# Second-layer (MLA) attention re-pipelined across head pairs: attend deferred by one pair, output moved to the transpose banks, new per-engine loops

A Trainium2 kernel in raw Bass, reviewed for correctness before it was run.

## The reference

~~~python
import math
import jax, jax.numpy as jnp
from jax import lax
import numpy as np
D_MODEL = 1024
BATCH = 1
SEQ = 512
DEPTH = 2
N_MIXERS = 2
N_FOX = (DEPTH + 1) // 2
N_MLA = DEPTH // 2
FOX_HEADS = 16
FOX_HEAD_DIM = D_MODEL // FOX_HEADS
MLA_HEADS = 16
MLA_NOPE_DIM = D_MODEL // MLA_HEADS
MLA_ROPE_DIM = MLA_NOPE_DIM // 2
MLA_V_DIM = D_MODEL // MLA_HEADS
MLA_Q_RANK = D_MODEL // 4
MLA_KV_RANK = D_MODEL // 8
D_FF = 4 * D_MODEL
Q_BLOCK = 128
ROPE_THETA = 10000.0
NORM_EPS = 1e-6
N_MOD = 6
kernel_name = "hybrid_fox_mla_adaln_trunk"
def rms_norm(x, g):
    x32 = x.astype(jnp.float32)
    y = x32 * lax.rsqrt(jnp.mean(x32 * x32, axis=-1, keepdims=True) + NORM_EPS)
    return y.astype(x.dtype) * g
def causal_block_attention(logits_fn, v):
    S = v.shape[1]
    outs = []
    for qb in range(S // Q_BLOCK):
        q0, q1 = qb * Q_BLOCK, (qb + 1) * Q_BLOCK
        logits = logits_fn(q0, q1)
        allowed = jnp.arange(q1)[None, :] <= jnp.arange(q0, q1)[:, None]
        logits = jnp.where(allowed, logits, -jnp.inf)
        p = jax.nn.softmax(logits, axis=-1).astype(v.dtype)
        outs.append(jnp.einsum('bhqk,bkhd->bqhd', p, v[:, :q1]))
    return jnp.concatenate(outs, axis=1)
def rope_cos_sin(positions, dim):
    inv_freq = ROPE_THETA ** (-jnp.arange(0, dim, 2, dtype=jnp.float32) / dim)
    ang = positions.astype(jnp.float32)[..., None] * inv_freq
    return jnp.cos(ang), jnp.sin(ang)
def apply_rope(x, cos, sin):
    half = x.shape[-1] // 2
    x1, x2 = x[..., :half], x[..., half:]
    cos = cos.astype(x.dtype)
    sin = sin.astype(x.dtype)
    return jnp.concatenate([x1 * cos - x2 * sin, x2 * cos + x1 * sin], axis=-1)
def fox_mixer(h, w_in, b_f, w_out):
    B, S, _ = h.shape
    proj = h @ w_in
    q = proj[..., :D_MODEL].reshape(B, S, FOX_HEADS, FOX_HEAD_DIM)
    k = proj[..., D_MODEL:2 * D_MODEL].reshape(B, S, FOX_HEADS, FOX_HEAD_DIM)
    v = proj[..., 2 * D_MODEL:3 * D_MODEL].reshape(B, S, FOX_HEADS, FOX_HEAD_DIM)
    log_f = jax.nn.log_sigmoid((proj[..., 3 * D_MODEL:] + b_f).astype(jnp.float32))
    F = jnp.cumsum(log_f, axis=1).transpose(0, 2, 1)
    scale = FOX_HEAD_DIM ** -0.5
    def logits_fn(q0, q1):
        s = jnp.einsum('bqhd,bkhd->bhqk', q[:, q0:q1], k[:, :q1],
                       preferred_element_type=jnp.float32)
        return s * scale + (F[:, :, q0:q1, None] - F[:, :, None, :q1])
    o = causal_block_attention(logits_fn, v)
    return o.reshape(B, S, D_MODEL) @ w_out
def mla_mixer(h, cos, sin, w_dq, q_norm_g, w_uq, w_dkv, kv_norm_g, w_ukv, w_out):
    B, S, _ = h.shape
    cq = rms_norm(h @ w_dq, q_norm_g)
    q = (cq @ w_uq).reshape(B, S, MLA_HEADS, MLA_NOPE_DIM + MLA_ROPE_DIM)
    q_nope = q[..., :MLA_NOPE_DIM]
    q_rope = apply_rope(q[..., MLA_NOPE_DIM:], cos[:, :, None, :], sin[:, :, None, :])
    dkv = h @ w_dkv
    ckv = rms_norm(dkv[..., :MLA_KV_RANK], kv_norm_g)
    k_rope = apply_rope(dkv[..., MLA_KV_RANK:], cos, sin)
    kv = (ckv @ w_ukv).reshape(B, S, MLA_HEADS, MLA_NOPE_DIM + MLA_V_DIM)
    k_nope = kv[..., :MLA_NOPE_DIM]
    v = kv[..., MLA_NOPE_DIM:]
    scale = (MLA_NOPE_DIM + MLA_ROPE_DIM) ** -0.5
    def logits_fn(q0, q1):
        s = jnp.einsum('bqhd,bkhd->bhqk', q_nope[:, q0:q1], k_nope[:, :q1],
                       preferred_element_type=jnp.float32)
        s = s + jnp.einsum('bqhd,bkd->bhqk', q_rope[:, q0:q1], k_rope[:, :q1],
                           preferred_element_type=jnp.float32)
        return s * scale
    o = causal_block_attention(logits_fn, v)
    return o.reshape(B, S, MLA_HEADS * MLA_V_DIM) @ w_out
def sq_relu_mlp(h, w1, w2):
    a = jax.nn.relu(h @ w1)
    return (a * a) @ w2
def setup_inputs(seed: int = 0) -> dict:
    key = jax.random.key(seed)
    ks = iter(jax.random.split(key, 32))
    D = D_MODEL
    def nrm(shape, fan_in, mult=1.0):
        return jax.random.normal(next(ks), shape, jnp.float32) * (mult * fan_in ** -0.5)
    def gain(shape):
        return 1.0 + 0.02 * jax.random.normal(next(ks), shape, jnp.float32)
    x = jax.random.normal(next(ks), (BATCH, SEQ, D), jnp.float32)
    c = jax.random.normal(next(ks), (BATCH, D), jnp.float32)
    offs = jax.random.randint(next(ks), (BATCH, 1), 0, 4096, dtype=jnp.int32)
    positions = (jnp.arange(SEQ, dtype=jnp.int32)[None, :] + offs).astype(jnp.int32)
    return {
        "x": x,
        "c": c,
        "positions": positions,
        "ada_w": nrm((DEPTH, D, N_MOD * D), D),
        "ada_b": 0.02 * jax.random.normal(next(ks), (DEPTH, N_MOD * D), jnp.float32),
        "norm_mix_g": gain((DEPTH, D)),
        "norm_mlp_g": gain((DEPTH, D)),
        "fox_w_in": nrm((N_FOX, D, 3 * D + FOX_HEADS), D),
        "fox_b_f": jax.random.uniform(next(ks), (N_FOX, FOX_HEADS), jnp.float32, 2.0, 6.0),
        "fox_w_out": nrm((N_FOX, D, D), D),
        "mla_w_dq": nrm((N_MLA, D, MLA_Q_RANK), D),
        "mla_q_norm_g": gain((N_MLA, MLA_Q_RANK)),
        "mla_w_uq": nrm((N_MLA, MLA_Q_RANK, MLA_HEADS * (MLA_NOPE_DIM + MLA_ROPE_DIM)), MLA_Q_RANK),
        "mla_w_dkv": nrm((N_MLA, D, MLA_KV_RANK + MLA_ROPE_DIM), D),
        "mla_kv_norm_g": gain((N_MLA, MLA_KV_RANK)),
        "mla_w_ukv": nrm((N_MLA, MLA_KV_RANK, MLA_HEADS * (MLA_NOPE_DIM + MLA_V_DIM)), MLA_KV_RANK),
        "mla_w_out": nrm((N_MLA, MLA_HEADS * MLA_V_DIM, D), MLA_HEADS * MLA_V_DIM),
        "mlp_w1": nrm((DEPTH, D, D_FF), D),
        "mlp_w2": nrm((DEPTH, D_FF, D), D_FF),
        "final_norm_g": gain((D,)),
    }
def reference(x, c, positions, ada_w, ada_b, norm_mix_g, norm_mlp_g,
              fox_w_in, fox_b_f, fox_w_out,
              mla_w_dq, mla_q_norm_g, mla_w_uq, mla_w_dkv, mla_kv_norm_g, mla_w_ukv, mla_w_out,
              mlp_w1, mlp_w2, final_norm_g):
    cos, sin = rope_cos_sin(positions, MLA_ROPE_DIM)
    c_act = jax.nn.silu(c)
    for i in range(DEPTH):
        mod = (c_act @ ada_w[i] + ada_b[i])[:, None, :]
        sh_m, sc_m, g_m, sh_f, sc_f, g_f = jnp.split(mod, N_MOD, axis=-1)
        h = rms_norm(x, norm_mix_g[i]) * (1 + sc_m) + sh_m
        j = i // N_MIXERS
        if i % N_MIXERS == 0:
            y = fox_mixer(h, fox_w_in[j], fox_b_f[j], fox_w_out[j])
        else:
            y = mla_mixer(h, cos, sin, mla_w_dq[j], mla_q_norm_g[j], mla_w_uq[j],
                          mla_w_dkv[j], mla_kv_norm_g[j], mla_w_ukv[j], mla_w_out[j])
        x = x + g_m * y
        h = rms_norm(x, norm_mlp_g[i]) * (1 + sc_f) + sh_f
        x = x + g_f * sq_relu_mlp(h, mlp_w1[i], mlp_w2[i])
    return rms_norm(x, final_norm_g)
_drawn_inputs = setup_inputs
def setup_inputs(seed=0):
    import zlib
    import numpy as np
    out = dict(_drawn_inputs(seed))
    spreads = {}
    factors = {'norm_mix_g': 5.379,
     'norm_mlp_g': 2.74,
     'mla_q_norm_g': 8.0,
     'mla_kv_norm_g': 8.0,
     'final_norm_g': 2.887}
    for name, (base, spread) in spreads.items():
        noise = np.random.default_rng([zlib.crc32(name.encode()), seed]).standard_normal(out[name].shape)
        drawn = base * np.exp(spread * noise) if base else spread * noise
        out[name] = __import__('jax').numpy.asarray(drawn.astype(out[name].dtype))
    for name, factor in factors.items():
        out[name] = (out[name] * factor).astype(out[name].dtype)
    return out
~~~

## The kernel before

This version passed the check below.

Parts that the change does not touch are left out, as marked.

~~~python
import math
from contextlib import ExitStack
import concourse.bass as bass
from concourse import mybir
F32 = mybir.dt.float32
F32R = mybir.dt.float32r
BF16 = mybir.dt.bfloat16
I32 = mybir.dt.int32
ALU = mybir.AluOpType
ACT = mybir.ActivationFunctionType
AXX = mybir.AxisListType.X
P = 128
T = 512
D = 1024
C = D // P
TB = T // P
HEADS = 16
HD = D // HEADS
ROPE = HD // 2
PAIRS = HEADS // 2
QR, KVR = D // 4, D // 8
DFF = 4 * D
GROUPS = DFF // (C * P)
UW = 256
UNIT = C * UW
HALF = UNIT // 2
ADA_UNITS = 2 * 6 * D // UW
ADA_START = 8
EPS = 1e-6
NEG = -1e30
INV_2PI = 1 / (2 * math.pi)
ROUND = 1.5 * 2.0 ** 23
TWO_PI_PARTS = (6.28125, 0.0019340515136718750, 1.2556659146e-06)
FOX_SCALE = HD ** -0.5
MLA_SCALE = (HD + ROPE) ** -0.5
MLA_K = HD + ROPE
F_AT = 96
PTS = 384
PTH = PTS * 3 + T
U_V = 0
U_QK = U_V + 4
U_FOUT = U_QK + PAIRS
U_MLP = (U_FOUT + 4, U_FOUT + 4 + 32 + 4 + PAIRS + 4)
U_DKV = U_MLP[0] + 32
U_DQ, U_MV, U_QROPE = U_DKV + 1, U_DKV + 2, U_DKV + 3
U_MQK = U_DKV + 4
U_MOUT = U_MQK + PAIRS
N_UNITS = U_MLP[1] + 32
MQK_W = 3 * P
D_V = 0
D_FOUT = 16
D_MLP = (D_FOUT + C, D_FOUT + C + 64 + 4 + 8 + 4 + C)
D_DKV = D_MLP[0] + 64
D_DQ, D_MV, D_QROPE = D_DKV + 2, D_DKV + 4, D_DKV + 12
D_MOUT = D_DKV + 16
RING = 4
TD_FOUT = 16
TD_MLP = (TD_FOUT + C, TD_FOUT + C + 32 + 16 + C)
TD_DKV = TD_MLP[0] + 32
TD_MOUT = TD_DKV + 16
ADA_ORDER = [(layer, w) for layer in range(2) for w in ("sc_m", "sh_m", "g_m", "sh_f", "sc_f", "g_f")]
ADA_EARLY = 16
ADA_GP = (1, 4, 8, 10, 12, 14)
ADA_STEPS = (8, 7)
ADA_SLOT = (0, 1, 2, 3, 4, 5, 6, 0, 3, 4, 5, 6, 0, 3, 4, 5)
# ... lines 66 to 68 left out
CV_C = 0
CV_ADAB = CV_C + C
CV_GMIX = CV_ADAB + 2 * ADA_UNITS
CV_GMLP = CV_GMIX + 2 * C
CV_GFIN = CV_GMLP + 2 * C
CV_GQ = CV_GFIN + C
CV_GKV = CV_GQ + 2
CV_BF = CV_GKV + 1
CV_N = CV_BF + 1
CC_ID = 0
CC_MASK = CC_ID + P
CC_FREQ = CC_MASK + P
CC_EPS = CC_FREQ + 1
CC_SIGN = CC_EPS + 1
CC_N = CC_SIGN + 1
def trunk(nc, xt, pos, cvec, cconst, ada, w_v, w_qk, w_f, w_fout, w_dkv, w_dq, w_mv, w_qrope, w_mqk, w_mout, w_mlp, f_dram, yt):
    ctx = ExitStack()
    with ctx:
        def sb(name, shape, dt):
            return ctx.enter_context(nc.sbuf_tensor(name, shape, dt))
        def sem(name):
            return ctx.enter_context(nc.semaphore(name))
# ... lines 91 to 118 left out
        ps = [ctx.enter_context(nc.psum_tensor(f"ps{i}", [P, T], F32)) for i in range(8)]
        S_BANK = [[ps[0], ps[1]], [ps[2], ps[3]]]
        T_BANK = [ps[4], ps[5]]
        PQ, PK = ps[6], ps[7]
# ... lines 123 to 273 left out
        def _(pool):
            nc.gpsimd.memset(ones[:], 1.0).then_inc(s_ones, 1)
            for s in range(2):
                pool.wait_ge(s_ones, 1)
                if s:
                    pool.wait_ge(s_zero, 1)
                nc.gpsimd.memset(qb[s][HD:HD + 2, :].bitcast(F32), 1.0).then_inc(s_zero, 1)
            def waits(*pairs):
                for sem, count in pairs:
                    pool.wait_ge(sem, count)
                pool.sem_inc(s_passed, 1)
            def ada_sum(a, idx, par, buf, arrived):
                acc = adaacc[:, 2 + par, :]
                step = 7 * idx
                if not (isinstance(idx, int) and idx < 2):
                    waits((s_adamm, a - 1))
                for hf in range(2):
                    waits(arrived(hf), (s_astep[1], step))
                    w = buf[:, hf * HALF:(hf + 1) * HALF]
                    wk = w.rearrange("p (k n) -> p k n", k=C // 2)
                    c = cact[:, hf * C // 2:(hf + 1) * C // 2].unsqueeze(2).to_broadcast([P, C // 2, UW])
                    nc.gpsimd.tensor_tensor(wk, wk, c, ALU.mult).then_inc(s_astep[1], 1)
                    waits((s_astep[1], step + 1))
                    nc.gpsimd.tensor_tensor(w[:, 0:HALF // 2], w[:, 0:HALF // 2], w[:, HALF // 2:HALF], ALU.add).then_inc(s_astep[1], 1)
                    waits((s_astep[1], step + 2))
                    out = w[:, 0:UW] if hf else acc
                    nc.gpsimd.tensor_tensor(out, w[:, 0:UW], w[:, UW:2 * UW], ALU.add).then_inc(s_astep[1], 1)
                    step = step + 3
                waits((s_astep[1], step))
                nc.gpsimd.tensor_tensor(acc, acc, w[:, 0:UW], ALU.add).then_inc(s_astep[1], 1)
            def pair_rows(layer, i, r, more, u, n):
                gp = PAIRS * layer + 2 * i + r
                def norm(st):
                    for s in range(2):
                        pr = prob[st % 2][s][:, 0:P * (st + 1)]
                        k = 2 * st + s
                        if st == 0 and s == 0:
                            before = (s_vlo, gp + 1)
                        elif st == 2 and s == 0 and more:
                            before = (s_wlo, 2 * u + 2)
                        else:
                            before = (s_norm, 8 * gp + k)
                        waits((s_rinv, 4 * gp + st + 1), before)
                        nc.gpsimd.tensor_scalar(pr, pr, rinv[:, st % 2, s:s + 1], 1.0, ALU.mult, ALU.mult).then_inc(s_norm, 1)
                waits((s_vhi, gp + 1), (s_norm, 8 * gp))
                nc.gpsimd.tensor_tensor(vs_lo[:], v_tok[:, :, bass.ds(P * (2 * i + r), P)], vs_hi[:].bitcast(F32), ALU.subtract).then_inc(s_vlo, 1)
                norm(0)
                norm(1)
                if more:
                    slot = r
                    for hf in range(2):
                        a, b = hf * (n // 2), (hf + 1) * (n // 2)
                        waits((s_whi, 2 * u + hf + 1), (s_wlo, 2 * u + 1) if hf else (s_norm, 8 * gp + 4))
                        nc.gpsimd.tensor_tensor(w_lo[:, slot, a:b], w_raw[:, a:b], w_hi[:, slot, a:b].bitcast(F32), ALU.subtract).then_inc(s_wlo, 1)
                norm(2)
                norm(3)
            pool.wait_ge(s_zero, 2)
            pool.wait_ge(s_cact, 3)
            for a in ADA_GP:
                idx, slot = ada_own(a)[1], ADA_SLOT[a]
                uses = 16 * sum(ADA_SLOT[b] == slot for b in range(a + 1))
                ada_sum(a, idx, idx % 2, ada_slots[slot], lambda hf: (s_ast[slot], uses))
            for layer, u0, n, then in ((0, U_QK, UNIT, U_FOUT), (1, U_MQK, MQK_W, U_MOUT)):
                waits((s_astep[1], 7 * (6 + 24 * layer)))
                with pool.Fori(0, 3) as i:
                    for r in range(2):
# ... lines 340 to 342 left out
                if layer == 0:
                    waits((s_norm, 8 * PAIRS))
                    with pool.Fori(0, GROUPS) as g:
                        for k in range(6):
# ... lines 347 to 349 left out
        def _(act):
            def split_hi(u, n=UNIT, used=None):
                if used is not None:
                    act.wait_ge(*used)
                for hf in range(2):
                    a, b = hf * (n // 2), (hf + 1) * (n // 2)
                    act.wait_ge(s_win[hf], 16 * u + 16)
                    nc.scalar.activation(w_hi[:, slot_of[0], a:b], w_raw[:, a:b], ACT.Copy).then_inc(s_whi, 1)
                slot_of[0] ^= 1
            slot_of = [0]
            def rstd(out, width, k):
# ... lines 361 to 363 left out
                act.wait_ge(s_ss, k + 1)
                nc.scalar.activation(out, T_BANK[1][:], ACT.Ln, bias=cc[:, CC_EPS:CC_EPS + 1], scale=1.0 / width).then_inc(s_ln, 1)
                act.wait_ge(s_ln, k + 1)
                nc.scalar.activation(out, out, ACT.Exp, scale=-0.5).then_inc(s_rstd, 1)
# ... lines 368 to 383 left out
            act.wait_ge(s_fin, 16)
            nc.scalar.activation(wf_hi[:, :, :].rearrange("p c h -> p (c h)"), wf_raw[:], ACT.Copy).then_inc(s_wf, 1)
            split_hi(0)
            rstd(sc[:, 7, :], D, 0)
# ... lines 388 to 391 left out
            act.wait_ge(s_fmm, 1)
            nc.scalar.activation(z, T_BANK[0][0:HEADS, :], ACT.Identity, bias=cv[0:HEADS, CV_BF:CV_BF + 1]).then_inc(s_fa, 1)
            act.wait_ge(s_fa, 1)
            nc.scalar.activation(za, z, ACT.Abs).then_inc(s_fa, 1)
# ... lines 396 to 399 left out
            act.wait_ge(s_fd, 3)
            nc.scalar.activation(f_rows[0], za, ACT.Copy, scale=-1.0).then_inc(s_fr, 1)
            def q_hi(layer, gp, first=False):
                scale = FOX_SCALE if layer == 0 else MLA_SCALE
                act.wait_ge(s_pq, gp + 1)
                if not first:
                    act.wait_ge(s_score, 8 * gp)
                for s in range(2):
                    nc.scalar.activation(qa[s][0:HD, :], PQ[s * HD:(s + 1) * HD, :], ACT.Copy, scale=scale).then_inc(s_qhi, 1)
            def k_hi(layer, gp):
                act.wait_ge(s_pk, gp + 1)
                for s in range(2):
                    nc.scalar.activation(ka[s][0:HD, :], PK[s * HD:(s + 1) * HD, :], ACT.Copy).then_inc(s_khi, 1)
            def exps(gp, st):
                for s in range(2):
                    n = P * (st + 1)
                    act.wait_ge(s_max, 2 * (4 * gp + st) + s + 1)
                    if st >= 2:
                        act.wait_ge(s_tr, 2 * (4 * gp + st) + s - 3)
                    nc.scalar.activation(prob[st % 2][s][:, 0:n], S_BANK[st % 2][s][:, 0:n], ACT.Exp,
                                         bias=nmax[:, st % 2, s:s + 1], accum_out=rsum[:, st % 2, s:s + 1]).then_inc(s_exp, 1)
            def pt_his(gp, st):
                for s in range(2):
                    act.wait_ge(s_tr, 2 * (4 * gp + st) + s + 1)
                    nc.scalar.activation(pt(s, pt_hi, st, st + 1), T_BANK[s][:, 0:P * (st + 1)].rearrange("p (j c) -> p j c", c=P),
                                         ACT.Copy).then_inc(s_pthi, 1)
            def attn(layer, i, r, more, unit):
                gp = PAIRS * layer + 2 * i + r
                act.wait_ge(s_pv, 2 * gp)
                nc.scalar.activation(vs_hi[:], v_tok[:, :, bass.ds(P * (2 * i + r), P)], ACT.Copy).then_inc(s_vhi, 1)
                exps(gp, 0)
                exps(gp, 1)
                if more:
                    split_hi(*unit, used=(s_pk, gp + 1))
                pt_his(gp, 0)
                exps(gp, 2)
                pt_his(gp, 1)
                exps(gp, 3)
                if more:
                    q_hi(layer, gp + 1)
                pt_his(gp, 2)
                pt_his(gp, 3)
                if more:
                    k_hi(layer, gp + 1)
                for s in range(2):
                    act.wait_ge(s_pv, 2 * gp + s + 1)
                    rows = slice(s * HD, (s + 1) * HD)
                    nc.scalar.activation(o_hi[rows, bass.ds(2 * i + r, 1), :].rearrange("p a t -> p (a t)"), S_BANK[1][s][rows, :], ACT.Copy).then_inc(s_ohi, 1)
            def attn_layer(layer, u0, n, then):
                split_hi(u0 + 1, n, used=(s_tile, D_MOUT if layer else D_FOUT))
                q_hi(layer, PAIRS * layer, first=(layer == 0))
                k_hi(layer, PAIRS * layer)
                with act.Fori(0, 3) as i:
                    for r in range(2):
                        attn(layer, i, r, True, (u0 + 2 * i + r + 2, n))
                attn(layer, 3, 0, True, (then, UNIT))
                attn(layer, 3, 1, False, None)
            def out_proj(layer, u0, d, td):
                n = 2 * layer + 1
                for k in range(4):
                    split_hi(u0 + k + 1, used=(s_tile, d + 2 * k) if k else (s_pk, PAIRS * (layer + 1)))
                    for c in (2 * k, 2 * k + 1):
                        act.wait_ge(s_tdve, td + c + 1)
                        squares(n, c)
                rstd(sc[:, 7, :], D, n + 2 * (n > 2))
                h_chunks(n, layer, "sh_f")
            def mlp_group(layer, g, last, after_u):
                base = 32 * layer + 8 * g
                for k in range(8):
# ... lines 469 to 478 left out
                    for j in (2 * k, 2 * k + 1):
                        if k < 4:
                            act.wait_ge(s_tile, D_MLP[layer] + 16 * g + j + 1)
                            nc.scalar.activation(sc[:, j % 2, :], ps[j % RING][:], ACT.Relu).then_inc(s_tact, 1)
                            act.wait_ge(s_sqr, base + j + 1)
                            nc.scalar.activation(o_hi[:, j, :], sc[:, 2 + j % 2, :], ACT.Copy).then_inc(s_ahi, 1)
                        elif last:
                            c = j - 8
                            act.wait_ge(s_tdve, TD_MLP[layer] + 8 * g + c + 1)
                            squares(2 * layer + 2, c)
            def mlp(layer, after_u):
# ... lines 490 to 498 left out
            ckv_raw, cq_raw, cq_n = prob[0][0], (prob[0][1], prob[1][0]), (prob[0][0], prob[1][1])
            act.wait_ge(s_tdve, TD_DKV + 1)
            nc.scalar.activation(sc[:, 4, :], ckv_raw, ACT.Square).then_inc(s_rpa, 1)
            act.wait_ge(s_kr, 3)
            nc.scalar.activation(qa[0][0:ROPE, :], sc[0:ROPE, 1, :], ACT.Copy).then_inc(s_rpa, 1)
            rstd(sc[:, 6, :], KVR, 3)
            split_hi(U_MV, D, used=(s_tile, D_DQ))
            act.wait_ge(s_rope, 1)
            nc.scalar.activation(o_hi[:, 7, :], sc[:, 5, :], ACT.Copy).then_inc(s_rpa, 1)
            act.wait_ge(s_kr, 4)
            for s in range(2):
                nc.scalar.activation(ka[s][HD:MLA_K, :], qa[0][0:ROPE, :].bitcast(F32), ACT.Copy).then_inc(s_rpa, 1)
                nc.scalar.activation(kb[s][HD:MLA_K, :], qa[1][0:ROPE, :].bitcast(F32), ACT.Copy).then_inc(s_rpa, 1)
            for k in range(2):
                act.wait_ge(s_tdve, TD_DKV + 3 + k)
                nc.scalar.activation(adab[:, 2 + k, :], cq_raw[k], ACT.Square).then_inc(s_rpa, 1)
            rstd(adab[:, 3, :], QR, 4)
            for k in range(2):
                act.wait_ge(s_rope, 4 + k)
                nc.scalar.activation(h_hi[:, k, :], cq_n[k], ACT.Copy).then_inc(s_rpa, 1)
            split_hi(U_QROPE, 2 * T, used=(s_tile, D_MV))
            split_hi(U_MQK, MQK_W, used=(s_tile, D_QROPE))
            for k in range(TB):
                act.wait_ge(s_qra, 3 * k + 3)
                nc.scalar.activation(h_hi[:, 2 + k, :], adab[:, 2, :], ACT.Copy, scale=MLA_SCALE).then_inc(s_rpa, 1)
            attn_layer(1, U_MQK, MQK_W, U_MOUT)
            out_proj(1, U_MOUT, D_MOUT, TD_MOUT)
            mlp(1, None)
            rstd(prob[0][0], D, 6)
        @block.vector
        def _(dve):
            slot_of = [0]
            def split_lo(u, n=UNIT):
                for hf in range(2):
                    a, b = hf * (n // 2), (hf + 1) * (n // 2)
                    dve.wait_ge(s_whi, 2 * u + hf + 1)
                    nc.vector.tensor_tensor(w_lo[:, slot_of[0], a:b], w_raw[:, a:b], w_hi[:, slot_of[0], a:b].bitcast(F32),
                                            ALU.subtract).then_inc(s_wlo, 1)
                slot_of[0] ^= 1
            def ada_sum(a, idx, par, k0=0, k1=C):
                early = isinstance(a, int) and a < ADA_EARLY
                slot = ADA_SLOT[a] if early else 0
# ... lines 541 to 632 left out
            def q_lo(layer, gp):
                scale = FOX_SCALE if layer == 0 else MLA_SCALE
                for s in range(2):
                    dve.wait_ge(s_qhi, 2 * gp + s + 1)
                    out = qa[s][HD:P, :] if layer == 0 else qb[s][0:HD, :]
                    nc.vector.scalar_tensor_tensor(out=out, in0=PQ[s * HD:(s + 1) * HD, :], scalar=scale, in1=qa[s][0:HD, :].bitcast(F32),
                                                   op0=ALU.mult, op1=ALU.subtract).then_inc(s_qlo, 1)
            def k_lo(layer, gp):
                for s in range(2):
                    dve.wait_ge(s_khi, 2 * gp + s + 1)
                    nc.vector.tensor_tensor(kb[s][0:HD, :], PK[s * HD:(s + 1) * HD, :], ka[s][0:HD, :].bitcast(F32), ALU.subtract).then_inc(s_klo, 1)
            def maxes(gp, st):
                for s in range(2):
                    dve.wait_ge(s_score, 2 * (4 * gp + st) + s + 1)
                    nc.vector.tensor_reduce(nmax[:, st % 2, s:s + 1], S_BANK[st % 2][s][:, 0:P * (st + 1)], AXX, ALU.max,
                                            negate=True).then_inc(s_max, 1)
            def rinvs(gp, st):
                dve.wait_ge(s_exp, 2 * (4 * gp + st) + 2)
                nc.vector.reciprocal(rinv[:, st % 2, :], rsum[:, st % 2, :]).then_inc(s_rinv, 1)
            def pt_los(gp, st):
                for s in range(2):
                    dve.wait_ge(s_pthi, 2 * (4 * gp + st) + s + 1)
                    nc.vector.tensor_tensor(pt(s, pt_lo, st, st + 1), T_BANK[s][:, 0:P * (st + 1)].rearrange("p (j c) -> p j c", c=P),
                                            pt(s, pt_hi, st, st + 1).bitcast(F32), ALU.subtract).then_inc(s_ptlo, 1)
            def attn(layer, i, r, more, a):
                gp = PAIRS * layer + 2 * i + r
# ... lines 659 to 668 left out
                pt_los(gp, 0)
                rinvs(gp, 2)
                pt_los(gp, 1)
                rinvs(gp, 3)
                if more:
                    q_lo(layer, gp + 1)
                pt_los(gp, 2)
                pt_los(gp, 3)
                if a is not None:
                    ada_sum(a, a - 6, r, 4, 8)
                if more:
                    k_lo(layer, gp + 1)
                for s in range(2):
                    dve.wait_ge(s_ohi, 2 * gp + s + 1)
                    rows = slice(s * HD, (s + 1) * HD)
                    hi = o_hi[rows, bass.ds(2 * i + r, 1), :].rearrange("p a t -> p (a t)").bitcast(F32)
                    lo = o_lo[rows, bass.ds(2 * i + r, 1), :].rearrange("p a t -> p (a t)")
                    nc.vector.tensor_tensor(lo, S_BANK[1][s][rows, :], hi, ALU.subtract).then_inc(s_olo, 1)
            def attn_layer(layer, u0, n):
                split_lo(u0 + 1, n)
                q_lo(layer, PAIRS * layer)
                k_lo(layer, PAIRS * layer)
                a0 = ADA_START + 8 if layer == 0 else None
                with dve.Fori(0, 3) as i:
                    for r in range(2):
                        attn(layer, i, r, True, None if a0 is None else a0 + 2 * i + r)
                attn(layer, 3, 0, True, None if a0 is None else a0 + 6)
                attn(layer, 3, 1, False, None if a0 is None else a0 + 7)
                if layer == 0:
                    ada_add(a0 + 7)
            def gated_add(layer, what, j, c):
                g = mcols(layer, what)
                nc.vector.scalar_tensor_tensor(out=x[:, c, :], in0=ps[j % RING][:], scalar=g[:, c:c + 1], in1=x[:, c, :],
                                               op0=ALU.mult, op1=ALU.add).then_inc(s_tdve, 1)
            def out_proj(layer, u0, d):
                slot_of[0] = (u0 + 1) % 2
                n = 2 * layer + 1
                for k in range(4):
                    split_lo(u0 + k + 1)
                    for c in (2 * k, 2 * k + 1):
                        dve.wait_ge(s_tile, d + c + 1)
                        gated_add(layer, "g_m", c, c)
                        if c:
# ... lines 712 to 715 left out
            def mlp_group(layer, g, last, after_u):
                base = 32 * layer + 8 * g
                a = 24 + 6 * g
                for k in range(8):
# ... lines 720 to 725 left out
                    for j in (2 * k, 2 * k + 1):
                        dve.wait_ge(s_tile, D_MLP[layer] + 16 * g + j + 1) if k >= 4 else dve.wait_ge(s_tact, base + j + 1)
                        if k < 4:
                            nc.vector.tensor_tensor(sc[:, 2 + j % 2, :], sc[:, j % 2, :], sc[:, j % 2, :], ALU.mult).then_inc(s_sqr, 1)
# ... lines 730 to 796 left out
            split_lo(U_MV, D)
            dve.wait_ge(s_rpa, 3)
            nc.vector.tensor_tensor(o_lo[:, 7, :], sc[:, 5, :], o_hi[:, 7, :].bitcast(F32), ALU.subtract).then_inc(s_rope, 1)
            for k in range(2):
                dve.wait_ge(s_tile, D_DQ + 1 + k)
                nc.vector.tensor_copy(cq_raw[k], ps[2 + k][:]).then_inc(s_tdve, 1)
            def v_tile(n):
                tk, half = n // 2, n % 2
                dve.wait_ge(s_tile, D_MV + n + 1)
                nc.vector.tensor_copy(v_tok[:, tk, half * T:(half + 1) * T], ps[n % RING][:]).then_inc(s_tdve, 1)
            v_tile(0)
            dve.wait_ge(s_rpa, 9)
            nc.vector.tensor_tensor(adab[:, 2, :], adab[:, 2, :], adab[:, 3, :], ALU.add).then_inc(s_rope, 1)
            for n in range(1, 5):
# ... lines 811 to 815 left out
            for k in range(2):
                dve.wait_ge(s_rpa, 10 + k)
                nc.vector.tensor_tensor(h_lo[:, k, :], cq_n[k], h_hi[:, k, :].bitcast(F32), ALU.subtract).then_inc(s_rope, 1)
            for n in range(5, 8):
                v_tile(n)
            split_lo(U_QROPE, 2 * T)
            split_lo(U_MQK, MQK_W)
            for k in range(TB):
                a, b = adab[:, 2, :], adab[:, 3, :]
                dve.wait_ge(s_tile, D_QROPE + k + 1)
                nc.vector.stream_shuffle(b, ps[k][:], swap).then_inc(s_qra, 1)
                if k:
                    dve.wait_ge(s_qrd, k)
                nc.vector.tensor_tensor(a, ps[k][:], cos_t, ALU.mult).then_inc(s_tdve, 1)
                dve.wait_ge(s_qra, 3 * k + 1)
                nc.vector.tensor_tensor(b, b, sin_t, ALU.mult).then_inc(s_qra, 1)
                dve.wait_ge(s_tdve, TD_DKV + 13 + k)
                dve.wait_ge(s_qra, 3 * k + 2)
                nc.vector.tensor_tensor(a, a, b, ALU.add).then_inc(s_qra, 1)
                dve.wait_ge(s_rpa, 12 + k)
                nc.vector.scalar_tensor_tensor(out=h_lo[:, 2 + k, :], in0=a, scalar=MLA_SCALE, in1=h_hi[:, 2 + k, :].bitcast(F32),
                                               op0=ALU.mult, op1=ALU.subtract).then_inc(s_qrd, 1)
            attn_layer(1, U_MQK, MQK_W)
            out_proj(1, U_MOUT, D_MOUT)
            mlp(1, None)
            dve.wait_ge(s_rstd, 7)
            for c in range(C):
                nc.vector.scalar_tensor_tensor(out=sc[:, c, :], in0=x[:, c, :], scalar=cv[:, CV_GFIN + c:CV_GFIN + c + 1], in1=prob[0][0],
                                               op0=ALU.mult, op1=ALU.mult).then_inc(s_yn, 1)
        @block.tensor
        def _(pe):
            def product(out, lhs, rhs, start, stop):
                nc.tensor.matmul(out, lhs[0], rhs[0], start=start, stop=False)
                nc.tensor.matmul(out, lhs[1], rhs[0], start=False, stop=False)
                return nc.tensor.matmul(out, lhs[0], rhs[1], start=False, stop=stop)
            def w_view(slot, kc, n):
                return [w[:, slot, 0:kc * n].rearrange("p (k n) -> p k n", k=kc) for w in (w_hi, w_lo)]
            def w_ready(u):
                pe.wait_ge(s_wlo, 2 * u + 2)
            def bank_free(first, n, td):
                pe.wait_ge(s_tdve, td + n - 3)
            def ada_mm(a, own, idx, par, col=0):
                pe.wait_ge(s_astep[own], ADA_STEPS[own] * (idx + 1))
                if col == 0 and not (isinstance(a, int) and a == 0):
                    pe.wait_ge(s_mod, a)
                for j in range(2):
                    mm = nc.tensor.matmul(ps[7][:, col + j:col + j + 1], adaacc[:, 2 * own + par, j * P:(j + 1) * P], ones[:, 0:1],
                                          start=True, stop=True)
                mm.then_inc(s_adamm, 1)
            def ada_early(a, col):
                own, idx = ada_own(a)
                ada_mm(a, own, idx, idx % 2, col)
            def sum_over_features(src):
                nc.tensor.matmul(T_BANK[1][:], ones[:], src, start=True, stop=True).then_inc(s_ss, 1)
            pe.wait_ge(s_ones, 1)
            for a in range(ADA_START):
# ... lines 872 to 899 left out
            for k in range(C):
                mm = product(T_BANK[0][0:HEADS, :], [w[:, k, :] for w in (wf_hi, wf_lo)], [h[:, k, :] for h in (h_hi, h_lo)],
                             k == 0, k == C - 1)
            mm.then_inc(s_fmm, 1)
            def q_part(layer, slot, k0, k1):
                if layer == 0:
                    w, n, at = w_view(slot, C, UW), C, 0
                else:
                    w, n, at = w_view(slot, 3, P), 2, 0
                for k in range(k0, min(k1, n)):
                    mm = product(PQ[:], [v[:, k, at:at + P] for v in w], [h[:, k, :] for h in (h_hi, h_lo)], k == 0, k == n - 1)
                    if k == n - 1:
                        mm.then_inc(s_pq, 1)
            def k_part(layer, slot, k0, k1):
                if layer == 0:
                    for k in range(k0, k1):
                        mm = product(PK[:], [v[:, k, P:2 * P] for v in w_view(slot, C, UW)], [h[:, k, :] for h in (h_hi, h_lo)],
                                     k == 0, k == C - 1)
                        if k == C - 1:
                            mm.then_inc(s_pk, 1)
                elif k0 == 0:
                    product(PK[:], [v[:, 2, :] for v in w_view(slot, 3, P)], [o[:, 7, :] for o in (o_hi, o_lo)],
                            True, True).then_inc(s_pk, 1)
            def scores(layer, gp, st):
                rows = (P, HD + 2) if layer == 0 else (MLA_K, MLA_K)
                n = P * (st + 1)
                for s in range(2):
                    out = S_BANK[st % 2][s]
                    if st == 0:
                        pe.wait_ge(s_qlo, 2 * gp + s + 1)
                        pe.wait_ge(s_klo, 2 * gp + s + 1)
                        if layer == 0:
                            pe.wait_ge(s_qx[s], 16 * gp + 16)
                            pe.wait_ge(s_kx[s], 16 * gp + 16)
                            pe.wait_ge(s_fx[s], 16 * gp + 16)
                        else:
                            pe.wait_ge(s_qx[s], 32 * gp + (32 - 16 * PAIRS))
                    if st == 1:
                        pe.wait_ge(s_olo, 2 * gp)
                    if st >= 2:
                        pe.wait_ge(s_exp, 2 * (4 * gp + st - 2) + s + 1)
                    q = [t[s][0:m, P * st:n] for t, m in zip((qa, qb), rows)]
                    k = [t[s][0:m, 0:n] for t, m in zip((ka, kb), rows)]
                    nc.tensor.matmul(out[:, 0:n], q[0], k[0], start=True, stop=False)
                    if layer == 0:
                        nc.tensor.matmul(out[:, 0:n], q[1], k[1], start=False, stop=False)
                    else:
                        nc.tensor.matmul(out[:, 0:n], q[1], k[0], start=False, stop=False)
                        nc.tensor.matmul(out[:, 0:n], q[0], k[1], start=False, stop=False)
                    nc.tensor.matmul(out[:, P * st:n], id_b[:], mask_b[:], start=False, stop=True).then_inc(s_score, 1)
            def transposes(gp, st):
                for s in range(2):
                    pe.wait_ge(s_norm, 2 * (4 * gp + st) + s + 1)
                    if st:
                        pe.wait_ge(s_ptlo, 2 * (4 * gp + st - 1) + s + 1)
                    for j in range(st + 1):
                        mm = nc.tensor.transpose(T_BANK[s][:, P * j:P * (j + 1)], prob[st % 2][s][:, P * j:P * (j + 1)], ident)
                    mm.then_inc(s_tr, 1)
            def attend(gp):
                pe.wait_ge(s_vlo, gp + 1)
                for s in range(2):
                    pe.wait_ge(s_ptlo, 2 * (4 * gp + 3) + s + 1)
                    for j in range(TB):
                        at = s * PTH + (PTS + P) * j
                        mm = product(S_BANK[1][s][:, P * j:T], [v[:, j, :] for v in (vs_hi, vs_lo)],
                                     [b[:, at:at + T - P * j] for b in (pt_hi, pt_lo)], j == 0, j == TB - 1)
                    mm.then_inc(s_pv, 1)
            def attn(layer, i, r, more, u, a):
                gp = PAIRS * layer + 2 * i + r
                slot = (r + 1) % 2
                if more:
                    w_ready(u)
                    pe.wait_ge(s_qlo, 2 * gp + 2)
                    q_part(layer, slot, 0, 4)
                scores(layer, gp, 0)
                if a is not None:
                    ada_mm(a - 1, 0, a - 7, (r + 1) % 2)
# ... lines 977 to 985 left out
                    pe.wait_ge(s_klo, 2 * gp + 2)
                    k_part(layer, slot, 0, 2)
                transposes(gp, 1)
                if more:
                    k_part(layer, slot, 2, 4)
                transposes(gp, 2)
                if more:
                    k_part(layer, slot, 4, 6)
                transposes(gp, 3)
                if more:
                    k_part(layer, slot, 6, 8)
                attend(gp)
            def attn_layer(layer, u0):
                w_ready(u0)
                q_part(layer, 0, 0, 8)
                if layer == 0:
                    pe.wait_ge(s_mod, ADA_START + 7)
                k_part(layer, 0, 0, 8)
                if layer == 0:
                    pe.wait_ge(s_tdve, TD_FOUT)
                    pe.wait_ge(s_zero, 2)
                else:
                    pe.wait_ge(s_tdve, TD_MOUT)
                    pe.wait_ge(s_rpa, 7)
                a0 = ADA_START + 8 if layer == 0 else None
                with pe.Fori(0, 3) as i:
# ... lines 1012 to 1017 left out
            def dense_tile(bank, w, at, rhs):
                for k in range(C):
                    mm = product(bank[:], [v[:, k, at:at + P] for v in w], [t[:, k, :] for t in rhs], k == 0, k == C - 1)
                mm.then_inc(s_tile, 1)
            def dense_pair(banks, w, rhs, ready, widths=(P, P)):
                for k in range(C):
                    if ready(k) is not None:
                        pe.wait_ge(*ready(k))
                    for t, m in enumerate(widths):
                        mm = product(banks[t][0:m, :], [v[:, k, t * P:t * P + m] for v in w], [b[:, k, :] for b in rhs], k == 0, k == C - 1)
                        if k == C - 1:
                            mm.then_inc(s_tile, 1)
            def out_proj(layer, u0, td):
                for n in range(4):
# ... lines 1032 to 1079 left out
            w_ready(U_DKV)
            pe.wait_ge(s_tdve, TD_DKV - 2)
            dense_pair(ps[0:2], w, (h_hi, h_lo), lambda k: (s_hlo, 2 * C + 1 + k), (KVR, ROPE))
            w_ready(U_DQ)
            for t in range(2):
                pe.wait_ge(s_tdve, TD_DKV - 1 + t)
                dense_tile(ps[2 + t], w_view(1, C, UW), t * P, (h_hi, h_lo))
                if t == 0:
                    pe.wait_ge(s_rpa, 1)
                    sum_over_features(sc[:, 4, :])
            w_ready(U_MV)
            pe.wait_ge(s_rope, 2)
            for n in range(2 * TB):
                tk, half = n // 2, n % 2
                pe.wait_ge(s_tdve, TD_DKV + n + 1)
                product(ps[n % RING][:], [o[:, 7, tk * P:(tk + 1) * P] for o in (o_hi, o_lo)],
                        [v[:, 0, half * T:(half + 1) * T] for v in w_view(0, 1, D)], True, True).then_inc(s_tile, 1)
                if n == 3:
                    pe.wait_ge(s_rope, 3)
                    sum_over_features(adab[:, 2, :])
            w_ready(U_QROPE)
            pe.wait_ge(s_rope, 7)
            for t in range(TB):
                pe.wait_ge(s_tdve, TD_DKV + t + 9)
                for k in range(2):
                    mm = product(ps[t][:], [v[:, k, t * P:(t + 1) * P] for v in w_view(1, 2, T)], [h[:, k, :] for h in (h_hi, h_lo)],
                                 k == 0, k == 1)
                mm.then_inc(s_tile, 1)
            attn_layer(1, U_MQK)
            out_proj(1, U_MOUT, TD_MOUT)
            mlp(1)
def columns(v):
    import numpy as np
    return np.ascontiguousarray(np.asarray(v).reshape(-1, P).T)
def units(w, n):
    import numpy as np
    k, m = w.shape
    return np.ascontiguousarray(w.reshape(k // P, P, m // n, n).transpose(2, 1, 0, 3)).reshape(m // n, P, -1)
def kernel(**inputs):
    import numpy as np
    import concourse.bacc as bacc
# ... lines 1121 to 1163 left out
    for name, arr in feeds.items():
        arr = np.ascontiguousarray(arr)
        arrays[name + "_dram"] = arr
        args[name] = nc.dram_tensor(name + "_dram", arr.shape, mybir.dt.from_np(arr.dtype), kind="ExternalInput").ap()
    args["yt"] = nc.dram_tensor("yt_dram", (P, C, T), F32, kind="ExternalOutput").ap()
    args["f_dram"] = nc.dram_tensor("f_rows_dram", (HEADS, 2, T), F32, kind="Internal").ap()
# ... lines 1170 to 1174 left out
~~~

## The change

The MLA layer gets its own attention loop on TensorE, ScalarE and VectorE, and Pool's order is adjusted to match. The value product of a pair is delayed until the next pair's first two score blocks have been issued, so TensorE works while the softmax of the new pair runs. The attend result goes to `T_BANK` instead of `S_BANK[1]`, so the new scores need not wait for the old output. Pair 0 is peeled, pairs 1 to 6 run in a three-trip loop of two, and pair 7 and the last attend follow.

~~~diff
--- before.py
+++ after.py
@@ -306,25 +306,30 @@
                 def norm(st):
                     for s in range(2):
                         pr = prob[st % 2][s][:, 0:P * (st + 1)]
                         k = 2 * st + s
-                        if st == 0 and s == 0:
+                        if st == 0 and s == 0 and layer == 0:
                             before = (s_vlo, gp + 1)
-                        elif st == 2 and s == 0 and more:
-                            before = (s_wlo, 2 * u + 2)
+                        elif st == 2 and s == 0 and (more or layer == 1):
+                            before = (s_wlo, 2 * u + 2) if more else (s_vlo, gp + 1)
                         else:
                             before = (s_norm, 8 * gp + k)
                         waits((s_rinv, 4 * gp + st + 1), before)
                         nc.gpsimd.tensor_scalar(pr, pr, rinv[:, st % 2, s:s + 1], 1.0, ALU.mult, ALU.mult).then_inc(s_norm, 1)
-                waits((s_vhi, gp + 1), (s_norm, 8 * gp))
-                nc.gpsimd.tensor_tensor(vs_lo[:], v_tok[:, :, bass.ds(P * (2 * i + r), P)], vs_hi[:].bitcast(F32), ALU.subtract).then_inc(s_vlo, 1)
+                def v_lo(done):
+                    waits((s_vhi, gp + 1), (s_norm, 8 * gp + done))
+                    nc.gpsimd.tensor_tensor(vs_lo[:], v_tok[:, :, bass.ds(P * (2 * i + r), P)], vs_hi[:].bitcast(F32), ALU.subtract).then_inc(s_vlo, 1)
+                if layer == 0:
+                    v_lo(0)
                 norm(0)
                 norm(1)
+                if layer == 1:
+                    v_lo(4)
                 if more:
                     slot = r
                     for hf in range(2):
                         a, b = hf * (n // 2), (hf + 1) * (n // 2)
-                        waits((s_whi, 2 * u + hf + 1), (s_wlo, 2 * u + 1) if hf else (s_norm, 8 * gp + 4))
+                        waits((s_whi, 2 * u + hf + 1), (s_wlo, 2 * u + 1) if hf else (s_norm, 8 * gp + 4) if layer == 0 else (s_vlo, gp + 1))
                         nc.gpsimd.tensor_tensor(w_lo[:, slot, a:b], w_raw[:, a:b], w_hi[:, slot, a:b].bitcast(F32), ALU.subtract).then_inc(s_wlo, 1)
                 norm(2)
                 norm(3)
             pool.wait_ge(s_zero, 2)
@@ -422,8 +427,43 @@
                 for s in range(2):
                     act.wait_ge(s_tr, 2 * (4 * gp + st) + s + 1)
                     nc.scalar.activation(pt(s, pt_hi, st, st + 1), T_BANK[s][:, 0:P * (st + 1)].rearrange("p (j c) -> p j c", c=P),
                                          ACT.Copy).then_inc(s_pthi, 1)
+            def o_his(gp, p, banks):
+                for s in range(2):
+                    act.wait_ge(s_pv, 2 * gp + s + 1)
+                    rows = slice(s * HD, (s + 1) * HD)
+                    nc.scalar.activation(o_hi[rows, bass.ds(p, 1), :].rearrange("p a t -> p (a t)"), banks[s][rows, :], ACT.Copy).then_inc(s_ohi, 1)
+            def latent_attn(p, first, more, unit):
+                gp = PAIRS + p
+                exps(gp, 0)
+                exps(gp, 1)
+                if not first:
+                    o_his(gp - 1, p - 1, T_BANK)
+                nc.scalar.activation(vs_hi[:], v_tok[:, :, bass.ds(P * p, P)], ACT.Copy).then_inc(s_vhi, 1)
+                if more:
+                    split_hi(*unit, used=(s_pk, gp + 1))
+                pt_his(gp, 0)
+                exps(gp, 2)
+                if more:
+                    q_hi(1, gp + 1)
+                pt_his(gp, 1)
+                exps(gp, 3)
+                if more:
+                    k_hi(1, gp + 1)
+                pt_his(gp, 2)
+                pt_his(gp, 3)
+            def latent_layer():
+                split_hi(U_MQK + 1, MQK_W, used=(s_tile, D_MOUT))
+                q_hi(1, PAIRS)
+                k_hi(1, PAIRS)
+                latent_attn(0, True, True, (U_MQK + 2, MQK_W))
+                with act.Fori(0, 3) as i:
+                    for r in range(2):
+                        u, n = U_MQK + 2 * i + r + 3, MQK_W
+                        latent_attn(2 * i + (r + 1), False, True, (u, n))
+                latent_attn(PAIRS - 1, False, False, None)
+                o_his(2 * PAIRS - 1, PAIRS - 1, T_BANK)
             def attn(layer, i, r, more, unit):
                 gp = PAIRS * layer + 2 * i + r
                 act.wait_ge(s_pv, 2 * gp)
                 nc.scalar.activation(vs_hi[:], v_tok[:, :, bass.ds(P * (2 * i + r), P)], ACT.Copy).then_inc(s_vhi, 1)
@@ -440,12 +480,9 @@
                 pt_his(gp, 2)
                 pt_his(gp, 3)
                 if more:
                     k_hi(layer, gp + 1)
-                for s in range(2):
-                    act.wait_ge(s_pv, 2 * gp + s + 1)
-                    rows = slice(s * HD, (s + 1) * HD)
-                    nc.scalar.activation(o_hi[rows, bass.ds(2 * i + r, 1), :].rearrange("p a t -> p (a t)"), S_BANK[1][s][rows, :], ACT.Copy).then_inc(s_ohi, 1)
+                o_his(gp, 2 * i + r, S_BANK[1])
             def attn_layer(layer, u0, n, then):
                 split_hi(u0 + 1, n, used=(s_tile, D_MOUT if layer else D_FOUT))
                 q_hi(layer, PAIRS * layer, first=(layer == 0))
                 k_hi(layer, PAIRS * layer)
@@ -520,9 +557,9 @@
             split_hi(U_MQK, MQK_W, used=(s_tile, D_QROPE))
             for k in range(TB):
                 act.wait_ge(s_qra, 3 * k + 3)
                 nc.scalar.activation(h_hi[:, 2 + k, :], adab[:, 2, :], ACT.Copy, scale=MLA_SCALE).then_inc(s_rpa, 1)
-            attn_layer(1, U_MQK, MQK_W, U_MOUT)
+            latent_layer()
             out_proj(1, U_MOUT, D_MOUT, TD_MOUT)
             mlp(1, None)
             rstd(prob[0][0], D, 6)
         @block.vector
@@ -677,14 +714,46 @@
                 if a is not None:
                     ada_sum(a, a - 6, r, 4, 8)
                 if more:
                     k_lo(layer, gp + 1)
+                o_los(gp, 2 * i + r, S_BANK[1])
+            def o_los(gp, p, banks):
                 for s in range(2):
                     dve.wait_ge(s_ohi, 2 * gp + s + 1)
                     rows = slice(s * HD, (s + 1) * HD)
-                    hi = o_hi[rows, bass.ds(2 * i + r, 1), :].rearrange("p a t -> p (a t)").bitcast(F32)
-                    lo = o_lo[rows, bass.ds(2 * i + r, 1), :].rearrange("p a t -> p (a t)")
-                    nc.vector.tensor_tensor(lo, S_BANK[1][s][rows, :], hi, ALU.subtract).then_inc(s_olo, 1)
+                    hi = o_hi[rows, bass.ds(p, 1), :].rearrange("p a t -> p (a t)").bitcast(F32)
+                    lo = o_lo[rows, bass.ds(p, 1), :].rearrange("p a t -> p (a t)")
+                    nc.vector.tensor_tensor(lo, banks[s][rows, :], hi, ALU.subtract).then_inc(s_olo, 1)
+            def latent_attn(p, first, more):
+                gp = PAIRS + p
+                maxes(gp, 0)
+                maxes(gp, 1)
+                rinvs(gp, 0)
+                rinvs(gp, 1)
+                if not first:
+                    o_los(gp - 1, p - 1, T_BANK)
+                maxes(gp, 2)
+                maxes(gp, 3)
+                pt_los(gp, 0)
+                rinvs(gp, 2)
+                if more:
+                    q_lo(1, gp + 1)
+                pt_los(gp, 1)
+                rinvs(gp, 3)
+                if more:
+                    k_lo(1, gp + 1)
+                pt_los(gp, 2)
+                pt_los(gp, 3)
+            def latent_layer():
+                split_lo(U_MQK + 1, MQK_W)
+                q_lo(1, PAIRS)
+                k_lo(1, PAIRS)
+                latent_attn(0, True, True)
+                with dve.Fori(0, 3) as i:
+                    for r in range(2):
+                        latent_attn(2 * i + (r + 1), False, True)
+                latent_attn(PAIRS - 1, False, False)
+                o_los(2 * PAIRS - 1, PAIRS - 1, T_BANK)
             def attn_layer(layer, u0, n):
                 split_lo(u0 + 1, n)
                 q_lo(layer, PAIRS * layer)
                 k_lo(layer, PAIRS * layer)
@@ -834,9 +903,9 @@
                 nc.vector.tensor_tensor(a, a, b, ALU.add).then_inc(s_qra, 1)
                 dve.wait_ge(s_rpa, 12 + k)
                 nc.vector.scalar_tensor_tensor(out=h_lo[:, 2 + k, :], in0=a, scalar=MLA_SCALE, in1=h_hi[:, 2 + k, :].bitcast(F32),
                                                op0=ALU.mult, op1=ALU.subtract).then_inc(s_qrd, 1)
-            attn_layer(1, U_MQK, MQK_W)
+            latent_layer()
             out_proj(1, U_MOUT, D_MOUT)
             mlp(1, None)
             dve.wait_ge(s_rstd, 7)
             for c in range(C):
@@ -933,9 +1002,9 @@
                             pe.wait_ge(s_kx[s], 16 * gp + 16)
                             pe.wait_ge(s_fx[s], 16 * gp + 16)
                         else:
                             pe.wait_ge(s_qx[s], 32 * gp + (32 - 16 * PAIRS))
-                    if st == 1:
+                    if st == 1 and layer == 0:
                         pe.wait_ge(s_olo, 2 * gp)
                     if st >= 2:
                         pe.wait_ge(s_exp, 2 * (4 * gp + st - 2) + s + 1)
                     q = [t[s][0:m, P * st:n] for t, m in zip((qa, qb), rows)]
@@ -954,15 +1023,15 @@
                         pe.wait_ge(s_ptlo, 2 * (4 * gp + st - 1) + s + 1)
                     for j in range(st + 1):
                         mm = nc.tensor.transpose(T_BANK[s][:, P * j:P * (j + 1)], prob[st % 2][s][:, P * j:P * (j + 1)], ident)
                     mm.then_inc(s_tr, 1)
-            def attend(gp):
+            def attend(gp, banks=S_BANK[1]):
                 pe.wait_ge(s_vlo, gp + 1)
                 for s in range(2):
                     pe.wait_ge(s_ptlo, 2 * (4 * gp + 3) + s + 1)
                     for j in range(TB):
                         at = s * PTH + (PTS + P) * j
-                        mm = product(S_BANK[1][s][:, P * j:T], [v[:, j, :] for v in (vs_hi, vs_lo)],
+                        mm = product(banks[s][:, P * j:T], [v[:, j, :] for v in (vs_hi, vs_lo)],
                                      [b[:, at:at + T - P * j] for b in (pt_hi, pt_lo)], j == 0, j == TB - 1)
                     mm.then_inc(s_pv, 1)
             def attn(layer, i, r, more, u, a):
                 gp = PAIRS * layer + 2 * i + r
@@ -994,8 +1063,39 @@
                 transposes(gp, 3)
                 if more:
                     k_part(layer, slot, 6, 8)
                 attend(gp)
+            def latent_attn(p, par, first, more, u):
+                gp = PAIRS + p
+                scores(1, gp, 0)
+                scores(1, gp, 1)
+                if not first:
+                    attend(gp - 1, T_BANK)
+                scores(1, gp, 2)
+                scores(1, gp, 3)
+                if not first:
+                    pe.wait_ge(s_olo, 2 * gp)
+                transposes(gp, 0)
+                if more:
+                    w_ready(u)
+                    q_part(1, (par + 1) % 2, 0, 2)
+                transposes(gp, 1)
+                if more:
+                    k_part(1, (par + 1) % 2, 0, 2)
+                transposes(gp, 2)
+                transposes(gp, 3)
+            def latent_layer():
+                w_ready(U_MQK)
+                q_part(1, 0, 0, 2)
+                k_part(1, 0, 0, 2)
+                pe.wait_ge(s_tdve, TD_MOUT)
+                pe.wait_ge(s_rpa, 7)
+                latent_attn(0, 0, True, True, U_MQK + 1)
+                with pe.Fori(0, 3) as i:
+                    for r in range(2):
+                        latent_attn(2 * i + (r + 1), (r + 1) % 2, False, True, U_MQK + 2 * i + (r + 2))
+                latent_attn(PAIRS - 1, 1, False, False, None)
+                attend(2 * PAIRS - 1, T_BANK)
             def attn_layer(layer, u0):
                 w_ready(u0)
                 q_part(layer, 0, 0, 8)
                 if layer == 0:
@@ -1104,9 +1204,9 @@
                 for k in range(2):
                     mm = product(ps[t][:], [v[:, k, t * P:(t + 1) * P] for v in w_view(1, 2, T)], [h[:, k, :] for h in (h_hi, h_lo)],
                                  k == 0, k == 1)
                 mm.then_inc(s_tile, 1)
-            attn_layer(1, U_MQK)
+            latent_layer()
             out_proj(1, U_MOUT, TD_MOUT)
             mlp(1)
 def columns(v):
     import numpy as np
~~~

## The check

The check is the build for the chip, then a run in the instruction-level simulator with its race detector on. The run must end, and the outputs must be finite and agree with the reference within bounds. The ways it can end:

A. it passes
B. a data race: two accesses to the same memory (SBUF, PSUM or DRAM) that nothing orders, a PSUM bank conflict among them
C. a semaphore race: a wait that different increments can meet, or an increment or clear that is not ordered with a wait and can change what the wait sees
D. deadlock or hang: instructions wait on each other for ever, whether the build finds the cycle, the simulator stops, or the run times out
E. NaN or inf turns up in an output or on the way
F. wrong values: finite, but they differ from the reference by more than the check allows
G. a read of memory that was never written or still holds another tile's data, or an access out of bounds
H. the build refuses the kernel: no space, an operand or instruction that the hardware rules do not allow, or a check of the builder such as low-precision accumulation
I. the chip stops the program with an error

## The review, before the run

**Banks.**
- `scores(1, gp, 1)` no longer waits on `s_olo`. `S_BANK[1]` was last read by `exps(gp-1, 3)`. TensorE is already behind that through `transposes(gp-1, 3)`, via `s_norm`, `s_rinv` and `s_exp`. Safe.
- `attend(gp-1, T_BANK)` overwrites the transposes of step 3. Their last reader is `pt_los`, and attend waits for `s_ptlo` 2(4(gp-1)+3)+s+1. Safe.
- `transposes(gp, 0)` overwrites the attend result after `pe.wait_ge(s_olo, 2 * gp)`. `o_los(gp-1)` brings `s_olo` to exactly 2gp. Safe.
- PQ and PK are rewritten only after `scores(gp, 0)` waited for `s_qlo` and `s_klo` 2gp+2. Safe.

**SBUF reuse.**
- `vs_hi` is rewritten after `o_his(gp-1, …)` waited for `s_pv` 2gp. `vs_lo` follows through `s_vhi`. Safe.
- `pt_hi` and `pt_lo` are rewritten after that same `s_pv` wait. Safe.
- `prob`, `rsum`, `rinv` and `nmax` are each ordered through `s_tr`, `s_norm`, `s_exp` or `s_score`. Safe.
- `o_hi[:, 7, :]` still feeds `k_part` up to pair 6 and is overwritten only by the final `o_his`. Safe.

**Cycles.** Attend of the previous pair needs `s_vlo` and `s_ptlo` from that pair only. ScalarE reaches `o_his` after `exps` 0 and 1, whose scores TensorE issues before attend. Pool's `v_lo(4)` needs `vs_hi`, which follows `o_his`. `norm(2)` needs `s_wlo`, whose split precedes `pt_his(gp, 0)`. No cycle was found.

**Pool's chain.** For layer 1 the order is norm 0, norm 1, `v_lo`, `w_lo`, norm 2, norm 3. The waits `s_norm` 8gp+4, `s_vlo` gp+1 and `s_wlo` 2u+2 follow that order, and the last pair uses `(s_vlo, gp + 1)`. Safe.

**Weight units.** This area deserves the least trust. Slots agree: ScalarE splits unit `U_MQK`+p+2 into slot p%2, Pool uses slot r, and TensorE reads slot (par+1)%2. Widths do not agree.

The ScalarE loop uses `u, n = U_MQK + 2 * i + r + 3, MQK_W` for pairs 1 to 6. At i=2, r=1 the pair is 6 and u = `U_MQK` + 8 = 60 = `U_MOUT`. That unit is a full out-projection unit of `UNIT` = 2048 columns, but n is 384. The old code peeled this pair with `attn(layer, 3, 0, True, (then, UNIT))`. Pool's calling loop is unchanged and still carries `then`, so its pair 6 must subtract at full width (its call line is not shown).

In trip i=2, r=1:
- ScalarE writes `w_hi[:, 0, 0:192]` and brings `s_whi` to 121. It then writes `w_hi[:, 0, 192:384]` and brings it to 122.
- Pool's first half has b = 1024. It waits only for `(s_whi, 2*u + 1)` = 121 and `(s_vlo, gp + 1)`, then reads `w_hi[:, 0, 0:1024]`.
- Columns 192 to 383 are therefore read by Pool and written by ScalarE with no ordering. Neither `s_vlo` nor any earlier wait covers the second activation. Pool waits for 122 only before its second half.

The `w_raw` reload is a possible second hazard. ScalarE's second piece reads columns 192:384, inside the first half of the load. If the next load of that half is released by Pool's first `s_wlo`, it is not ordered with this read either.

Columns 384:2047 of `w_hi` also keep older units. They were written earlier, so they are not NaN. `w_lo` = raw − stale is no longer small, and `product` drops lo×lo, so the out-projection would lose the accuracy of the split. That is a value fault behind the race.

**Build.** Expressions such as `PAIRS + p` and `bass.ds(p, 1)` have the forms already used. Shapes match.

Chances: A 3%, B 86%, C 1%, D 2%, E 1%, F 5%, G 1%, H 1%, I 0%.

Forecast: B.

## The result

The version failed with a data race.

~~~text
RaceCondition: Single-core race (core 0)
WRITE(w_hi) without proper synchronization with prior op READ(w_hi) which is Pool instruction #379, but this WRITE is only synchronized with Pool instructions through #373.
Prior Instruction I-2091 :  PL TensorTensor out=[dt.float32r@w_lo_set:[[4096, 128], [1, 1024]]] in=[dt.float32@w_raw_set:[[2048, 128], [1, 1024]], dt.float32@w_hi_set:[[4096, 128], [1, 1024]]] op=AluOpType.subtract  update:S[w_lo_done]++1
Current Instruction I-3281 : ACT Activation wait:S[w_in1]>=R[Activation_tmp_3276] out=[dt.float32r@w_hi_set+192:[[4096, 128], [1, 192]]] in=[dt.float32@w_raw_set+192:[[2048, 128], [1, 192]], 0, 1, 0] func=ActivationFunctionType.Copy  update:S[w_hi_done]++1
~~~

## The repair

A later version passed the same check. Against the failing version:

~~~diff
--- before.py
+++ after.py
@@ -451,22 +451,23 @@
                 if more:
                     k_hi(1, gp + 1)
                 pt_his(gp, 2)
                 pt_his(gp, 3)
             def latent_layer():
                 split_hi(U_MQK + 1, MQK_W, used=(s_tile, D_MOUT))
                 q_hi(1, PAIRS)
                 k_hi(1, PAIRS)
                 latent_attn(0, True, True, (U_MQK + 2, MQK_W))
-                with act.Fori(0, 3) as i:
+                with act.Fori(0, 2) as i:
                     for r in range(2):
-                        u, n = U_MQK + 2 * i + r + 3, MQK_W
-                        latent_attn(2 * i + (r + 1), False, True, (u, n))
+                        latent_attn(2 * i + (r + 1), False, True, (U_MQK + 2 * i + r + 3, MQK_W))
+                latent_attn(5, False, True, (U_MQK + 7, MQK_W))
+                latent_attn(6, False, True, (U_MOUT, UNIT))
                 latent_attn(PAIRS - 1, False, False, None)
                 o_his(2 * PAIRS - 1, PAIRS - 1, T_BANK)
             def attn(layer, i, r, more, unit):
                 gp = PAIRS * layer + 2 * i + r
                 act.wait_ge(s_pv, 2 * gp)
                 nc.scalar.activation(vs_hi[:], v_tok[:, :, bass.ds(P * (2 * i + r), P)], ACT.Copy).then_inc(s_vhi, 1)
                 exps(gp, 0)
                 exps(gp, 1)
                 if more:
~~~

## Why

**The fault.** Units are counted from the constants: `U_QK` = 4, `U_FOUT` = 12, `U_MLP[0]` = 16, `U_DKV` = 48, `U_MQK` = 52 and `U_MOUT` = 60. ScalarE's new loop gives every pair the same width:

`u, n = U_MQK + 2 * i + r + 3, MQK_W`

At i=2, r=1 this is pair 6 and u = 60, which is `U_MOUT`. That unit holds `UNIT` = 2048 columns per partition, but n is `MQK_W` = 384. The former ScalarE code peeled this pair as `attn(layer, 3, 0, True, (then, UNIT))`. Pool's calling loop was not changed and still handles this unit at full width.

**The order of events.**
1. ScalarE's first activation writes columns 0:192 of slot 0 and raises `s_whi` to 121.
2. Pool's first subtract waits for `(s_whi, 2 * u + hf + 1)`, which is 121, and for `(s_vlo, gp + 1)`. It then reads columns 0:1024.
3. ScalarE's second activation writes columns 192:384. It waits only for the load on `s_win[1]`, so nothing places it before or after Pool's read.

**The tool's message matches this.** The read spans `[1, 1024]` from offset 0 of `w_hi_set`, which is slot 0. The write is `w_hi_set+192`, 192 wide, also in slot 0. Its wait value is a register, which fits an instruction inside a loop. Slot 0 is filled by r=1, so by pairs 2, 4 and 6. For pairs 2 and 4 Pool's half is 192 columns, so only the third trip meets a read of 1024.

The gap from #373 to #379 fits as well, if only data instructions are numbered. ScalarE is ordered after pair 5's last normalisation, because `transposes(gp - 1, 3)` precedes the new scores on TensorE. Pool's next six data instructions are four normalisations, `v_lo(4)` and the first weight subtract.

**The repair.** The lines that remove the fault are `with act.Fori(0, 2) as i:` together with `latent_attn(6, False, True, (U_MOUT, UNIT))`. Pair 6 leaves the loop and gets the full width. ScalarE's first piece is then columns 0:1024, exactly what Pool reads after 121. The second piece is 1024:2048, which Pool reads after 122.

`latent_attn(5, False, True, (U_MQK + 7, MQK_W))` keeps pair 5's unit and width. It is there because the shortened loop ends at pair 4. Moving the unit expression into the call changes nothing.

The slots still alternate correctly: pair 5 takes slot 1 and pair 6 takes slot 0.

This is a cure and not only a silenced check. Before it, columns 384:2048 of `w_hi` were never split for `U_MOUT`, and now they are.

**Not settled.** Pool's calls of `pair_rows` are left out above. The width for pair 6 is taken from the message, and the width for pairs 2 and 4 from the `MQK_W` in the header of Pool's loop. The absolute number 379 cannot be counted from the printed lines. Whether the reload of `w_raw` also raced is not shown, since the run stopped at the first race. The size of the numerical error was never measured.

## On a chip

Yes, by the code: if Pool reads columns 192:384 before ScalarE rewrites them, `w_lo` holds raw minus the old `w_hi` while `w_hi` holds the new value, so their sum is no longer the weight and the out-projection is wrong. The Trainium skill's architecture overview says engines run independently and that unsynchronised access to the same memory is a real hazard. Columns 384:2048 would stay stale under any timing and lose accuracy, because `product` drops the lo×lo term; no chip run is shown.

## The review in hindsight

The forecast was right, in letter and in cause. The deciding step was evaluating the loop's unit expression at its last trip: "At i=2, r=1 the pair is 6 and u = `U_MQK` + 8 = 60 = `U_MOUT`." Comparing the width there with the old peeled call showed the mismatch, and the column ranges and `s_whi` values gave the race.

The review inferred Pool's full width from the unchanged loop that still carries `then`, and said that the call line was not shown. The tool's 1024-column read bears the inference out.

The suspected `w_raw` reload hazard was offered as a possibility only, and the run neither confirms nor refutes it. The review also saw the stale columns and rightly put them behind the race, as a later value fault.

## What to carry to other kernels

When peeled iterations are folded into a loop, evaluate every index and width at the first and last trip, and compare them with what the old peeled calls passed. When one buffer is filled by one engine and consumed by another in halves, check that both use the same split width on every trip. Equal semaphore counts do not show that the increments cover the columns being read. If the loops of only some engines change, check the shared parameters against the engine whose loop did not.
